# A change to a kernel

A Trainium2 kernel in Tile. Each change is traced through the code before it is run; then its result is given, and at the end why.

## The inputs

From the reference program:

~~~python
D_MODEL = 2048
BATCH = 1
SEQ = 256
DEPTH = 2
N_HEADS = 8
HEAD_DIM = 128
ATTN_W = N_HEADS * HEAD_DIM
CONV_CH = D_MODEL // 2
CONV_K = 31
FFN_HIDDEN = ((8 * D_MODEL // 3 + 255) // 256) * 256
PLE_DIM = 256
Q_BLOCK = 128
EPS = 1e-6
IN_COLS = 2 * CONV_CH + 3 * ATTN_W + N_HEADS + 2 * D_MODEL
NEG_INF = -1e30
kernel_name = "hybrid_conformer_fox_gated_trunk"
_drawn_inputs = setup_inputs
def setup_inputs(seed: int = 0) -> dict:
    key = jax.random.key(seed)
    ks = jax.random.split(key, 20)
    f32 = jnp.float32
    def w(k, shape, fan_in):
        return jax.random.normal(k, shape, f32) * (fan_in ** -0.5)
    def gain(k, shape):
        return 1.0 + 0.02 * jax.random.normal(k, shape, f32)
    return {
        "x": jax.random.normal(ks[0], (BATCH, SEQ, D_MODEL), f32),
        "p": jax.random.normal(ks[1], (DEPTH, BATCH, SEQ, PLE_DIM), f32),
        "norm_mix_g": gain(ks[2], (DEPTH, D_MODEL)),
        "w_in": w(ks[3], (DEPTH, D_MODEL, IN_COLS), D_MODEL),
        "b_forget": 2.0 + 0.1 * jax.random.normal(ks[4], (DEPTH, N_HEADS), f32),
        "conv_w": w(ks[5], (DEPTH, CONV_K, CONV_CH), CONV_K),
        "conv_b": 0.02 * jax.random.normal(ks[6], (DEPTH, CONV_CH), f32),
        "conv_ln_g": gain(ks[7], (DEPTH, CONV_CH)),
        "conv_ln_b": 0.02 * jax.random.normal(ks[8], (DEPTH, CONV_CH), f32),
        "w_conv_out": w(ks[9], (DEPTH, CONV_CH, D_MODEL), CONV_CH),
        "w_attn_out": w(ks[10], (DEPTH, ATTN_W, D_MODEL), ATTN_W),
        "w_out": w(ks[11], (DEPTH, D_MODEL, D_MODEL), D_MODEL),
        "norm_ffn_g": gain(ks[12], (DEPTH, D_MODEL)),
        "w_gate_up": w(ks[13], (DEPTH, D_MODEL, 2 * FFN_HIDDEN), D_MODEL),
        "w_down": w(ks[14], (DEPTH, FFN_HIDDEN, D_MODEL), FFN_HIDDEN),
        "norm_ple_g": gain(ks[15], (DEPTH, D_MODEL)),
        "w_ple_gate": w(ks[16], (DEPTH, D_MODEL, D_MODEL), D_MODEL),
        "w_ple_proj": w(ks[17], (DEPTH, PLE_DIM, D_MODEL), PLE_DIM),
        "final_g": gain(ks[18], (D_MODEL,)),
    }
def setup_inputs(seed=0):
    import zlib
    import numpy as np
    out = dict(_drawn_inputs(seed))
    spreads = {}
    factors = {'norm_mix_g': 4.308,
     'b_forget': 3.949,
     'conv_b': 3.081,
     'conv_ln_g': 5.787,
     'conv_ln_b': 6.8,
     'norm_ffn_g': 3.315,
     'norm_ple_g': 8.0,
     'final_g': 2.844}
    for name, (base, spread) in spreads.items():
        noise = np.random.default_rng([zlib.crc32(name.encode()), seed]).standard_normal(out[name].shape)
        drawn = base * np.exp(spread * noise) if base else spread * noise
        out[name] = __import__('jax').numpy.asarray(drawn.astype(out[name].dtype))
    for name, factor in factors.items():
        out[name] = (out[name] * factor).astype(out[name].dtype)
    return out
~~~

## The kernel

This version passes the check below.

~~~python
import math
from collections import deque
from contextlib import ExitStack
import concourse.bass as bass
import concourse.tile as tile
from concourse import mybir
from concourse._compat import with_exitstack
from concourse.masks import make_identity
F32 = mybir.dt.float32
F32R = mybir.dt.float32r
AF = mybir.ActivationFunctionType
ALU = mybir.AluOpType
AX = mybir.AxisListType
P = 128
D = 2048
S = 256
L = 2
H = 8
HD = 128
CH = 1024
CK = 31
FF = 5632
EPS = 1e-6
NEG = -1e30
KD = D // P
KC = CH // P
N4 = D // 512
NV = 3 * KD + KC * CK + 3 * KC
FFN_PARTS = (3, 4, 4)
PAIRS = 28
WARM = 14
RAWS = 8
CONV = 7
PAUSE = 2 * CONV, lambda: None
GLU, VALUE, KEY, QUERY, GATE_A, GATE_B = (0, 2), (4, 5), (6, 8), (7, 9), 10, 14
@with_exitstack
def trunk(ctx, tc, xT, xR, pT, wI, wF, wC, wA, wOut, wGU, wD, wPG, wPP, vec, bF, gF, out):
    nc = tc.nc
    pool = lambda name, bufs, **kw: ctx.enter_context(tc.tile_pool(name=name, bufs=bufs, **kw))
    const = pool("const", 1)
    pairs = pool("pairs", PAIRS)
    raws = pool("raws", RAWS)
    whs = pool("whs", 5)
    wls = pool("wls", 5)
    tmps = pool("tmps", 4)
    keep = pool("keep", 2)
    pmm = pool("pmm", 2, space=bass.MemoryType.PSUM)
    pms = pool("pms", 4, space=bass.MemoryType.PSUM)
    act, dve, pe = nc.scalar, nc.vector, nc.tensor
    uid = iter(range(1 << 30))
    def pair(dtype=F32):
        return pairs.tile([P, 2, 512], dtype, tag="pair", name=f"pair{next(uid)}")
    def tmp():
        return tmps.tile([P, 512], F32, tag="tmp", name=f"tmp{next(uid)}")
    def small(n=2):
        return keep.tile([P, 16], F32, tag="small", name=f"small{next(uid)}", bufs=8)[:, :n]
    def bank_mm():
        return pmm.tile([P, 2, 512], F32, tag="mm", name=f"mm{next(uid)}")
    def bank_ms():
        return pms.tile([P, 512], F32, tag="ms", name=f"ms{next(uid)}")
    turns = deque()
    tasks = deque()
    background = deque()
    credit = [0]
    def run():
        for _ in range(len(turns)):
            turns.popleft()()
        if tasks:
            tasks.popleft()()
    def fill(n):
        credit[0] += n
        while background and credit[0] > 0:
            cost, op = background.popleft()
            credit[0] -= cost
            op()
        if not background:
            credit[0] = 0
    xt = const.tile([P, 2, D], F32, tag="xt", name="xt")
    vecs = const.tile([P, L * NV], F32, tag="vecs", name="vecs")
    bfs = const.tile([P, L, H], F32, tag="bfs", name="bfs")
    ident = const.tile([P, P], F32, tag="ident", name="ident")
    make_identity(nc, ident)
    ones = const.tile([P, P], F32, tag="ones", name="ones")
    nc.gpsimd.memset(ones, 1.0)
    inv_c = const.tile([P, 1], F32, tag="inv_c", name="inv_c")
    nc.gpsimd.memset(inv_c, 1.0 / CH)
    mean_c = const.tile([P, P], F32, tag="mean_c", name="mean_c")
    nc.gpsimd.memset(mean_c, 1.0 / CH)
    mhalf = const.tile([P, 2], F32, tag="mhalf", name="mhalf")
    nc.gpsimd.memset(mhalf, -0.5)
    upper = const.tile([P, S], F32, tag="upper", name="upper")
    nc.gpsimd.memset(upper, 1.0)
    nc.gpsimd.affine_select(
        out=upper[:, :P], in_=upper[:, :P], compare_op=ALU.is_ge, fill=0.0, base=0,
        pattern=[[1, P]], channel_multiplier=-1,
    )
    cmask = const.tile([P, S], F32, tag="cmask", name="cmask")
    nc.gpsimd.memset(cmask, 0.0)
    nc.gpsimd.affine_select(
        out=cmask[:, P:], in_=cmask[:, P:], compare_op=ALU.is_ge, fill=NEG, base=0,
        pattern=[[-1, P]], channel_multiplier=1,
    )
    nident = const.tile([P, P], F32R, tag="nident", name="nident")
    lf = const.tile([P, 2, P], F32, tag="lf", name="lf")
    nc.gpsimd.memset(lf, 0.0)
    def fetch(src):
        raw = raws.tile([P, 2, 512], F32, tag="raw", name=f"raw{next(uid)}")
        nc.sync.dma_start(raw.rearrange("p k n -> p (k n)"), src)
        return raw
    def split(raw):
        h = whs.tile([P, 2, 512], F32R, tag="wh", name=f"wh{next(uid)}")
        l = wls.tile([P, 2, 512], F32R, tag="wl", name=f"wl{next(uid)}")
        act.activation(h, raw, AF.Copy)
        dve.tensor_tensor(l, raw, h.bitcast(F32), op=ALU.subtract)
        recent[0] = h
        return h, l
    recent = [None]
    def fetch_first(src):
        parts = []
        keep = tc.keep_in_program_order
        for half in range(2):
            raw = raws.tile([P, 2, 512], F32, tag="raw", name=f"raw{next(uid)}")
            h = whs.tile([P, 2, 512], F32R, tag="wh", name=f"wh{next(uid)}")
            l = wls.tile([P, 2, 512], F32R, tag="wl", name=f"wl{next(uid)}")
            c = half * 1024
            if half == 0:
                for k in range(2):
                    nc.scalar.dma_start(raw[:, k, :], src[:, k * 512 : (k + 1) * 512])
                warm()
                load_x(0, 2, 4)
            else:
                nc.sync.dma_start(raw.rearrange("p k n -> p (k n)"), src[:, c : c + 1024])
            for k in range(2):
                keep(act.activation(h[:, k, :], raw[:, k, :], AF.Copy))
                keep(dve.tensor_tensor(l[:, k, :], raw[:, k, :], h[:, k, :].bitcast(F32), op=ALU.subtract))
                take(0, 2 * half + k, 2 * half + k + 1, keep)
            parts.append((h, l))
        return parts
    class Sum:
        def __init__(self, n, bank):
            self.n, self.left, self.bank = n, n, bank
        @property
        def t(self):
            return self.bank()
        def add(self, xh, xl, wh, wl):
            start = self.left == self.n
            self.left -= 1
            pe.matmul(self.t, lhsT=xh, rhs=wh, start=start, stop=False)
            pe.matmul(self.t, lhsT=xh, rhs=wl, start=False, stop=False)
            pe.matmul(self.t, lhsT=xl, rhs=wh, start=False, stop=self.left == 0)
    def once(make):
        made = []
        def get():
            if not made:
                made.append(make())
            return made[0]
        return get
    def sums_of_blocks(n1, n2=None):
        t = once(bank_mm)
        return t, Sum(n1, lambda: t()[:, 0, :]), Sum(n1 if n2 is None else n2, lambda: t()[:, 1, :])
    def plain(sums, xs, k0, parts, blocks=range(2)):
        h, l = parts
        for kk in range(2):
            for b in blocks:
                xh, xl = xs[k0 + kk]
                sums[b].add(xh(b), xl(b), h[:, kk, :], l[:, kk, :])
    def await_x(xs, ks):
        while not all(k in xs for k in ks):
            assert turns or tasks
            run()
    def chunk(groups, xs, first=False):
        n = sum(len(ks) for _, ks in groups)
        if n == 2:
            sums = [Sum(n, once(bank_ms)) for _ in range(2)]
        else:
            t, *sums = sums_of_blocks(n)
        for src, ks in groups:
            if first:
                parts = fetch_first(src)
                first = False
            else:
                parts = [split(fetch(src[:, o * 512 : (o + 2) * 512])) for o in range(0, len(ks), 2)]
            await_x(xs, ks)
            for j, p in enumerate(parts):
                plain(sums, xs, ks[2 * j], p)
            run()
            fill(CONV)
        return t() if n > 2 else [b.t for b in sums]
    def fast_chunks(fast, w1, w2, xs, ks, first, by_block=None):
        nf, nk = 2 * len(fast), 4 * len(ks)
        p1, q5, q6, q7 = (Sum(nf, once(bank_ms)) for _ in range(4))
        c1, c11, c12 = sums_of_blocks(nf + nk)
        c2, c21, c22 = sums_of_blocks(nf + nk, nk)
        if by_block is not None:
            c22 = Sum(nk, once(bank_ms))
        left = deque()
        for w, sums in ((w1, (c11, c12)), (w2, (c21, c22))):
            for g, k0 in enumerate(ks):
                for half in range(2):
                    left.append((w[len(fast) + g][:, half * 1024 : (half + 1) * 1024], sums, k0 + 2 * half))
        state = dict(quiet=True)
        def go(n=1):
            for _ in range(n):
                src, sums, k0 = left.popleft()
                parts = split(fetch(src))
                await_x(xs, (k0, k0 + 1))
                plain(sums, xs, k0, parts)
                if not state["quiet"]:
                    fill(CONV // 2 + len(left) % 2)
                    run()
        def product(to, operand, raw):
            h, l = split(raw)
            xh, xl = operand
            for kk in range(2):
                to.add(xh(kk), xl(kk), h[:, kk, :], l[:, kk, :])
        add = lambda o, a, b: dve.tensor_tensor(o, a, b, op=ALU.add)
        sub = lambda o, a, b: dve.tensor_tensor(o, a, b, op=ALU.subtract)
        u1, u2 = pair(), pair()
        for g, f in enumerate(fast):
            a11, sm = fetch(w1[g][:, :1024]), fetch(w2[g][:, :1024])
            nc.gpsimd.dma_start(sm.rearrange("p k n -> p (k n)"), w1[g][:, :1024], accum_op=ALU.add)
            a22, a12 = fetch(w2[g][:, 1024:]), fetch(w1[g][:, 1024:])
            product(p1, f(B11), a11)
            product(c21, f(N4X), a22)
            go()
            product(c11, f(B21), a12)
            if len(left) > 2 * len(ks):
                go()
            if nk == 8 and len(fast) == 1:
                run()
            product(q7, f(T3), sm)
            add(sm, sm, a22)
            product(q6, f(T2), sm)
            sub(a11, sm, a11)
            product(q5, f(M1), a11)
            add(a12, a12, sm)
            product(c12, f(B22), a12)
        act.activation(u1[:, 0, :], p1.t, AF.Copy)
        sub(u1[:, 1, :], u1[:, 0, :], q6.t)
        add(u2[:, 0, :], u1[:, 1, :], q7.t)
        add(u1[:, 1, :], u1[:, 1, :], q5.t)
        add(u2[:, 1, :], u2[:, 0, :], q5.t)
        state["quiet"] = False
        go(len(left) - 2 * len(ks))
        add(u1, u1, c1())
        first(u1)
        if by_block is None:
            go(len(left))
            sub(u2, c2(), u2)
            return u2
        go(len(left) - 4)
        held = [(split(fetch(src)), k0) for src, _, k0 in left]
        for b, c in enumerate((c21, c22)):
            for parts, k0 in held:
                plain([c, c], xs, k0, parts, [b])
            sub(u2[:, b, :], c.t, u2[:, b, :])
            by_block(b, u2)
    def by_four(w, n=N4):
        return [(w[g], range(4 * g, 4 * g + 4)) for g in range(n)]
    def halves(o, src, scale=None, done=lambda op: op):
        hi, lo = o[..., :S], o[..., S:]
        if scale is None:
            act.activation(hi, src, AF.Copy)
            dve.tensor_tensor(lo, src, hi.bitcast(F32), op=ALU.subtract)
        else:
            done(act.activation(hi, src, AF.Copy, scale=scale))
            done(dve.scalar_tensor_tensor(lo, src, scale, hi.bitcast(F32), op0=ALU.mult, op1=ALU.subtract))
    def turned(src):
        for half in range(2):
            pt = bank_ms()
            for kk in range(2):
                for b in range(2):
                    c = (2 * half + kk) * P
                    pe.transpose(pt[:, kk * S + b * P : kk * S + (b + 1) * P], src(b)[:, c : c + P], ident)
            yield half, pt.rearrange("p (k s) -> p k s", k=2)
    def by_blocks(o):
        return (lambda b: o[:, b * P : (b + 1) * P]), (lambda b: o[:, S + b * P : S + (b + 1) * P])
    B11, B12, B21, B22, M1, T2, T3, N4X = range(8)
    class Fast:
        def __init__(self):
            self.f = None
        def take(self, half, pt, gains=None):
            src = pt.rearrange("p k (b s) -> p b k s", b=2)
            if half == 0:
                self.f = [pair().rearrange("p a (n k s) -> p (a n) k s", n=2, k=2) for _ in range(2)]
            to = self.f[0][:, 2 * half : 2 * half + 2]
            if gains is None:
                act.activation(to, src, AF.Copy)
            else:
                for kk in range(2):
                    act.activation(to[:, :, kk, :], src[:, :, kk, :], AF.Copy, scale=gains[kk])
            if half == 1:
                self.make()
        def make(self):
            f = lambda n: self.f[n // 4][:, n % 4]
            sub = lambda o, a, b, op: dve.tensor_tensor(f(o), f(a), f(b), op=op)
            sub(M1, B11, B12, ALU.subtract)
            sub(T2, M1, B22, ALU.add)
            sub(T3, B22, B12, ALU.subtract)
            sub(N4X, B21, T2, ALU.subtract)
            self.h, self.l = [], []
            for t in self.f:
                h, l = (pair(F32R).rearrange("p a b -> p (a b)") for _ in range(2))
                t = t.rearrange("p n k s -> p (n k s)")
                act.activation(h, t, AF.Copy)
                dve.tensor_tensor(l, t, h.bitcast(F32), op=ALU.subtract)
                self.h.append(h.rearrange("p (n k s) -> p n k s", n=4, k=2))
                self.l.append(l.rearrange("p (n k s) -> p n k s", n=4, k=2))
            self.f = None
        def __call__(self, which):
            h, l = self.h[which // 4][:, which % 4], self.l[which // 4][:, which % 4]
            return (lambda kk: h[:, kk, :]), (lambda kk: l[:, kk, :])
        def column_tiles(self):
            for k in range(4):
                j, kk = divmod(k, 2)
                yield (
                    lambda b, j=j, kk=kk: self.h[0][:, 2 * j + b, kk, :],
                    lambda b, j=j, kk=kk: self.l[0][:, 2 * j + b, kk, :],
                )
        def both(self):
            for k in range(4):
                j, kk = divmod(k, 2)
                yield self.h[0][:, 2 * j : 2 * j + 2, kk, :], self.l[0][:, 2 * j : 2 * j + 2, kk, :]
    def operand(xs, k0, src, fast=None):
        for half, pt in turned(src):
            if fast is not None:
                fast.take(half, pt)
                continue
            o = pair(F32R)
            halves(o, pt)
            for kk in range(2):
                xs[k0 + 2 * half + kk] = by_blocks(o[:, kk, :])
        if fast is not None:
            xs.update(zip(range(k0, k0 + 4), fast.column_tiles()))
    class Norm:
        def __init__(self, gcol, fast=0):
            self.gcol, self.xs, self.tiles = gcol, {}, {}
            self.fast = [Fast() for _ in range(fast)]
            self.ss = small(8)
        def gain(self, k):
            return vecs[:, self.gcol + k : self.gcol + k + 1]
        def squares(self, n, blocks=range(2)):
            for b in blocks:
                act.activation(
                    tmp(), xt[:, b, n * 512 : (n + 1) * 512], AF.Square,
                    accum_out=self.ss[:, b * 4 + n : b * 4 + n + 1],
                )
        def turn(self, n):
            for half, pt in turned(lambda b: xt[:, b, n * 512 : (n + 1) * 512]):
                if n < len(self.fast):
                    self.fast[n].take(half, pt, [self.gain(4 * n + 2 * half + kk) for kk in range(2)])
                    if half == 1:
                        self.xs.update(zip(range(4 * n, 4 * n + 4), self.fast[n].column_tiles()))
                    continue
                o = pair(F32R)
                for kk in range(2):
                    k = 4 * n + 2 * half + kk
                    halves(o[:, kk, :], pt[:, kk, :], self.gain(k))
                    self.tiles[k] = o[:, kk, :]
                    self.xs[k] = by_blocks(self.tiles[k])
        def finish(self, blocks=2, b=0):
            if b == 0:
                self.rt = keep.tile([P, 2], F32, tag="rt", name=f"rt{next(uid)}", bufs=3)
            ms = small(blocks)
            ss = self.ss[:, 4 * b : 4 * (b + blocks)]
            dve.tensor_reduce(ms, ss.rearrange("p (b n) -> p b n", b=blocks), axis=AX.X, op=ALU.add)
            dve.tensor_scalar(ms, ms, 1.0 / D, EPS, op0=ALU.mult, op1=ALU.add)
            nc.gpsimd.tensor_tensor(self.rt[:, b : b + blocks], ms, mhalf[:, :blocks], op=ALU.pow)
        def r(self, b):
            return self.rt[:, b : b + 1]
    def advance(norm, n):
        norm.squares(n)
        turns.append(lambda: norm.turn(n))
        if n == N4 - 1:
            norm.finish()
    def rstd_c(q):
        ps = [bank_ms() for _ in range(2)]
        ms = small()
        for b in range(2):
            pe.matmul(ps[b][:, :1], lhsT=q[:, b * P : (b + 1) * P], rhs=inv_c, start=True, stop=True)
        for b in range(2):
            dve.tensor_scalar(ms[:, b : b + 1], ps[b][:, :1], EPS, None, op0=ALU.add)
        rt = small()
        nc.gpsimd.tensor_tensor(rt, ms, mhalf, op=ALU.pow)
        ps2 = bank_ms()
        dg = tmp()
        dve.tensor_scalar(dg[:, :P], ident, rt[:, 0:1], None, op0=ALU.mult)
        act.activation(dg[:, P:S], ident, AF.Copy, scale=rt[:, 1:2])
        pe.matmul(ps2[:, :S], lhsT=ones, rhs=dg[:, :S], start=True, stop=True)
        rb = keep.tile([P, S], F32, tag="lsum", name=f"rb{next(uid)}", bufs=1)
        act.activation(rb, ps2[:, :S], AF.Copy)
        return rb
    norm = Norm(0)
    xin = [pair() for _ in range(4)]
    def load_x(q, lo=0, hi=4):
        nc.sync.dma_start(
            xin[q].rearrange("p a b -> p (a b)")[:, lo * S : hi * S],
            xT[:, 4 * q + lo : 4 * q + hi, :].rearrange("p k s -> p (k s)"),
        )
    def take(q, lo=0, hi=4, done=lambda op: op):
        for k in range(lo, hi):
            if k % 2 == 0:
                o = pair(F32R)
                norm.tiles[4 * q + k], norm.tiles[4 * q + k + 1] = o[:, 0, :], o[:, 1, :]
            norm.xs[4 * q + k] = by_blocks(norm.tiles[4 * q + k])
            halves(
                norm.tiles[4 * q + k], xin[q].rearrange("p a b -> p (a b)")[:, k * S : (k + 1) * S],
                norm.gain(4 * q + k), done,
            )
    nc.sync.dma_start(vecs[:, :KD], vec[:, :KD])
    load_x(0, 0, 2)
    def warm():
        act.activation(small(), ones[:, :2], AF.Copy)
        t = bank_ms()
        for _ in range(WARM):
            pe.matmul(t[:, :P], lhsT=ones, rhs=ones, start=True, stop=True)
    def early():
        norm.fast = [Fast() for _ in range(2)]
        for q, f in enumerate(norm.fast):
            for j in range(2):
                f.take(
                    j, xin[q][:, j, :].rearrange("p (k s) -> p k s", k=2),
                    [norm.gain(4 * q + 2 * j + kk) for kk in range(2)],
                )
            norm.xs.update(zip(range(4 * q, 4 * q + 4), f.column_tiles()))
    def rest(q):
        def go():
            take(q)
            load_x(q + 1) if q < 3 else None
            turns.append(rest(q + 1) if q < 3 else lambda: late(0))
        return go
    def late(b):
        if b < 2:
            act.activation(xt[:, b, :1], recent[0][:, 0, :1], AF.Copy)
            nc.sync.dma_start(xt[:, b, :], xR[:, b, :])
            turns.append(lambda: late(b + 1))
            return
        if b == 2:
            nc.sync.dma_start(vecs[:, KD:], vec[:, KD:])
            nc.sync.dma_start(bfs, bF.rearrange("l h -> (l h)").partition_broadcast(P))
        for n in range(N4):
            norm.squares(n, [b - 2])
        if b == 2:
            turns.append(lambda: late(3))
            return
        norm.finish()
        turns.append(early)
    for i in range(L):
        base = i * NV
        g_ffn, g_ple, c_w = base + KD, base + 2 * KD, base + 3 * KD
        c_b = c_w + KC * CK
        c_lg, c_lb = c_b + KC, c_b + 2 * KC
        col = lambda n: vecs[:, n : n + 1]
        def project(c, first=False):
            return chunk(by_four(wI[i, c]), norm.xs, first)
        u, cv = [], []
        def conv_ops(cs):
            for j in range(CK):
                for c in cs:
                    def op(c=c, j=j):
                        w = col(c_w + c * CK + j)
                        if j == 0:
                            dve.tensor_scalar(
                                cv[c], u[c][:, :S], w, col(c_b + c), op0=ALU.mult, op1=ALU.add
                            )
                        else:
                            dve.scalar_tensor_tensor(
                                cv[c], u[c][:, j : j + S], w, cv[c], op0=ALU.mult, op1=ALU.add,
                            )
                    yield 1, op
        def conv_in(hh, us):
            for half, pt in turned(lambda b: us[:, b, :]):
                for kk in range(2):
                    c = len(u)
                    uc = pairs.tile([P, 2, 512], F32, tag="pair", name=f"pair{next(uid)}") if c % 3 == 0 else None
                    if uc is not None:
                        conv_in.tile = uc.rearrange("p a b -> p (a b)")
                    uc = conv_in.tile[:, (c % 3) * 320 : (c % 3) * 320 + CK - 1 + S]
                    nc.gpsimd.memset(uc[:, : CK - 1], 0.0)
                    act.activation(uc[:, CK - 1 :], pt[:, kk, :], AF.Copy)
                    u.append(uc)
                    if c % 4 == 0:
                        conv_in.out = pair()
                    cv.append(conv_in.out[:, (c % 4) // 2, (c % 2) * S : (c % 2 + 1) * S])
                c = len(u)
                background.extend(conv_ops([c - 2, c - 1]))
        for hh in range(2):
            first = i == 0 and hh == 0
            if first:
                turns.append(lambda: (load_x(1), turns.append(rest(1))))
            pa = project(GLU[hh], first)
            at, gt = pair(), pair()
            act.activation(at, pa, AF.Copy)
            pg = project(GLU[hh] + 1)
            for b in range(2):
                act.activation(gt[:, b, :], pg[:, b, :], AF.Sigmoid, scale=norm.r(b))
                dve.scalar_tensor_tensor(
                    at[:, b, :], at[:, b, :], norm.r(b), gt[:, b, :], op0=ALU.mult, op1=ALU.mult
                )
            turns.append(lambda hh=hh, at=at: conv_in(hh, at))
        wf = tmps.tile([P, KD, H], F32, tag="tmp", name=f"wf{next(uid)}")
        nc.sync.dma_start(wf, wF[i].rearrange("p (k h) -> p k h", h=H))
        wfc = tmps.tile([P, KD, 2, H], F32R, tag="tmp", name=f"wfc{next(uid)}")
        act.activation(wfc[:, :, 0, :], wf, AF.Copy)
        dve.tensor_tensor(wfc[:, :, 1, :], wf, wfc[:, :, 0, :].bitcast(F32), op=ALU.subtract)
        fls = tmp()
        chs = keep.tile([P, 512], F32R, tag="chs", name=f"chs{next(uid)}", bufs=1)
        ct = keep.tile([P, 16], F32, tag="ct", name=f"ct{next(uid)}", bufs=1)
        def logits():
            pf = bank_ms()
            lhsT = lambda k: wfc[:, k].rearrange("p a h -> p (a h)")
            for k in range(8, KD):
                pe.matmul(pf[:16, :], lhsT=lhsT(k), rhs=norm.tiles[k], start=(k == 8), stop=False)
            for k, (hi, lo) in enumerate(part for f in norm.fast for part in f.both()):
                pe.matmul(pf[:16, :S], lhsT=lhsT(k), rhs=hi, start=False, stop=False)
                pe.matmul(pf[:16, S:], lhsT=lhsT(k), rhs=lo, start=False, stop=(k == 7))
            act.activation(fls[:16, :], pf[:16, :], AF.Copy)
        def log_forget():
            pf = bank_ms()
            for b in range(2):
                for n in range(2):
                    c = b * 32 + n * 16
                    pe.transpose(
                        pf[:, c : c + 16], fls[:16, n * S + b * P : n * S + (b + 1) * P], ident[:16, :16]
                    )
            fl = small(16)
            dve.tensor_reduce(
                fl.rearrange("p (b h) -> p b h", h=H),
                pf[:, :64].rearrange("p (b m h) -> p b h m", b=2, h=H), axis=AX.X, op=ALU.add,
            )
            for b in range(2):
                dve.scalar_tensor_tensor(
                    fl[:, b * H : (b + 1) * H], fl[:, b * H : (b + 1) * H], norm.r(b), bfs[:, i, :],
                    op0=ALU.mult, op1=ALU.add,
                )
            ab = small(16)
            dve.tensor_scalar(ab, fl, -1.0, None, op0=ALU.mult)
            dve.tensor_tensor(ab, ab, fl, op=ALU.min)
            e = small(16)
            act.activation(e, ab, AF.Exp)
            z = small(16)
            dve.tensor_scalar(z, e, 2.0, None, op0=ALU.add)
            dve.reciprocal(z, z)
            dve.tensor_tensor(z, z, e, op=ALU.mult)
            z2 = small(16)
            dve.tensor_tensor(z2, z, z, op=ALU.mult)
            s = small(16)
            dve.tensor_scalar(s, z2, 1.0 / 17, 1.0 / 15, op0=ALU.mult, op1=ALU.add)
            for m in range(13, 0, -2):
                dve.tensor_tensor(s, s, z2, op=ALU.mult)
                dve.tensor_scalar(s, s, 1.0 / m, None, op0=ALU.add)
            dve.tensor_tensor(s, s, z, op=ALU.mult)
            dve.tensor_scalar(fl, fl, 0.0, None, op0=ALU.min)
            for b in range(2):
                sl = slice(b * H, (b + 1) * H)
                dve.scalar_tensor_tensor(lf[:, b, :H], s[:, sl], -2.0, fl[:, sl], op0=ALU.mult, op1=ALU.add)
        def running_sums():
            pc = bank_ms()
            pe.matmul(pc[:, :S], lhsT=lf[:, 0, :], rhs=upper, start=True, stop=False)
            pe.matmul(pc[:, P:S], lhsT=lf[:, 1, :], rhs=upper[:, :P], start=False, stop=True)
            halves(chs, pc[:, :S])
            pt0 = bank_ms()
            pe.matmul(pt0[:, :H], lhsT=upper[:, :P], rhs=lf[:, 0, :H], start=True, stop=True)
            act.activation(ct[:, :H], pt0[:, :H], AF.Copy)
            pt1 = bank_ms()
            pe.matmul(pt1[:, :H], lhsT=upper[:, P:], rhs=lf[:, 0, :H], start=True, stop=False)
            pe.matmul(pt1[:, :H], lhsT=upper[:, :P], rhs=lf[:, 1, :H], start=False, stop=True)
            act.activation(ct[:, H:], pt1[:, :H], AF.Copy)
        tasks.extend([logits, log_forget, *[lambda: None] * 3, running_sums])
        v = []
        for gq in range(2):
            pv_ = project(VALUE[gq])
            t = pair()
            for b in range(2):
                act.activation(t[:, b, :], pv_[:, b, :], AF.Copy, scale=norm.r(b))
            v.append(t)
        if i == 0:
            act.activation(nident, ident, AF.Copy, scale=-1.0)
        rq = keep.tile([P, 2], F32, tag="rq", name=f"rq{next(uid)}", bufs=1)
        dve.tensor_scalar(rq, norm.rt, 1.0 / math.sqrt(HD), None, op0=ALU.mult)
        kT, qT = {}, {}
        o_att = {}
        o_pairs = {}
        def by_column(c, to, h0, r):
            pp = project(c)
            t = pair()
            for b in range(2):
                act.activation(t[:, b, :], pp[:, b, :], AF.Copy, scale=r[:, b : b + 1])
            def turn():
                for half, pt in turned(lambda b: t[:, b, :]):
                    if half == 0:
                        turn.o = pair()
                    act.activation(turn.o[:, half, :], pt.rearrange("p k s -> p (k s)"), AF.Copy)
                    for kk in range(2):
                        to[h0 + 2 * half + kk] = turn.o[:, half, kk * S : (kk + 1) * S]
            turns.append(turn)
        def scores(hd):
            st = {}
            def sc():
                q, kt = qT[hd], kT[hd]
                st["p"] = tmp()
                for b in range(2):
                    n = (b + 1) * P
                    ps = bank_ms()
                    pe.matmul(ps[:, :n], lhsT=q[:, b * P : n], rhs=kt[:, :n], start=True, stop=False)
                    row = nident[:, hd : hd + 1].to_broadcast([P, P])
                    pe.matmul(ps[:, :n], lhsT=row, rhs=chs[:, S : S + n], start=False, stop=False)
                    pe.matmul(ps[:, :n], lhsT=row, rhs=chs[:, :n], start=False, stop=True)
                    t = st["p"][:, b * P : b * P + n]
                    dve.scalar_tensor_tensor(
                        t, ps[:, :n], ct[:, b * H + hd : b * H + hd + 1],
                        cmask[:, S - n :], op0=ALU.add, op1=ALU.add,
                    )
                    nm = small(3)
                    dve.tensor_reduce(nm[:, 0:1], t, axis=AX.X, op=ALU.max, negate=True)
                    act.activation(t, t, AF.Exp, bias=nm[:, 0:1], accum_out=nm[:, 1:2])
                    dve.reciprocal(nm[:, 2:3], nm[:, 1:2])
                    dve.tensor_scalar(t, t, nm[:, 2:3], None, op0=ALU.mult)
            def tr():
                pr = st["p"]
                pt = bank_ms()
                for n in range(3):
                    pe.transpose(pt[:, n * P : (n + 1) * P], pr[:, n * P : (n + 1) * P], ident)
                tt = tmp()
                act.activation(tt[:, : S + P], pt[:, : S + P], AF.Copy)
                st["t"] = tt
            def pv():
                tt = st["t"]
                po = bank_ms()
                vh = v[hd // 4]
                hs = slice((hd % 4) * HD, (hd % 4 + 1) * HD)
                pe.matmul(po[:, :S], lhsT=vh[:, 0, hs], rhs=tt[:, :S], start=True, stop=False)
                pe.matmul(po[:, P:S], lhsT=vh[:, 1, hs], rhs=tt[:, S : S + P], start=False, stop=True)
                if hd % 2 == 0:
                    o_pairs[hd // 2] = pair(F32R)
                o = o_pairs[hd // 2][:, hd % 2, :]
                halves(o, po[:, :S])
                o_att[hd] = by_blocks(o)
            return sc, tr, pv
        def attend(h0):
            heads = [scores(h0 + n) for n in range(4)]
            for n in range(4 + 2):
                if n >= 2:
                    tasks.append(heads[n - 2][2])
                if 1 <= n <= 4:
                    tasks.append(heads[n - 1][1])
                if n < 4:
                    tasks.append(heads[n][0])
        for hh in range(2):
            by_column(KEY[hh], kT, 4 * hh, norm.rt)
            by_column(QUERY[hh], qT, 4 * hh, rq)
            turns.append(lambda hh=hh: attend(4 * hh))
        o_conv = {}
        def conv_norm():
            sm = tmp()
            yield 1, lambda: dve.tensor_tensor(sm[:, :S], cv[0], cv[1], op=ALU.add)
            for c in range(2, KC):
                yield 1, lambda c=c: dve.tensor_tensor(sm[:, :S], sm[:, :S], cv[c], op=ALU.add)
            yield PAUSE
            ps = bank_ms()
            sq = keep.tile([P, S], F32, tag="lsum", name=f"lsum{next(uid)}", bufs=1)
            def center(c):
                if c == 0:
                    pe.matmul(ps[:, :S], lhsT=mean_c, rhs=sm[:, :S], start=True, stop=True)
                dve.scalar_tensor_tensor(cv[c], ps[:, :S], -1.0, cv[c], op0=ALU.mult, op1=ALU.add)
                if c == 0:
                    act.activation(sq, cv[c], AF.Square)
                else:
                    t = tmp()[:, :S]
                    act.activation(t, cv[c], AF.Square)
                    dve.tensor_tensor(sq, sq, t, op=ALU.add)
            for c in range(KC):
                yield 2, lambda c=c: center(c)
            r = {}
            def stat():
                r["rb"] = rstd_c(sq)
            yield PAUSE
            yield 6, stat
            def finish(c):
                t = cv[c]
                dve.tensor_tensor(t, t, r["rb"], op=ALU.mult)
                z = tmp()[:, :S]
                act.activation(z, t, AF.Sigmoid, scale=col(c_lg + c), bias=col(c_lb + c))
                dve.tensor_scalar(t, t, col(c_lg + c), col(c_lb + c), op0=ALU.mult, op1=ALU.add)
                dve.tensor_tensor(t, t, z, op=ALU.mult)
                if c % 2 == 0:
                    r["o"] = pair(F32R)
                o = r["o"][:, c % 2, :]
                halves(o, t)
                o_conv[c] = by_blocks(o)
            for c in range(KC):
                yield 4, lambda c=c: finish(c)
        def lazy(gen):
            it = gen()
            def step():
                f = next(it, None)
                if f is not None:
                    credit[0] -= f[0]
                    f[1]()
                    background.appendleft((0, step))
            return 0, step
        background.append(lazy(conv_norm))
        def sigmoids(c, nf):
            ts = []
            def gate(t):
                for b in range(2):
                    act.activation(t[:, b, :], t[:, b, :], AF.Sigmoid, scale=norm.r(b))
                ts.append(t)
            gate(fast_chunks(norm.fast[:nf], wI[i, c], wI[i, c + 1], norm.xs, range(4 * nf, KD, 4), gate))
            return ts
        def gated_by(t, pp):
            dve.tensor_tensor(t, t, pp, op=ALU.mult)
        y_att = sigmoids(GATE_B, 2) + sigmoids(GATE_B + 2, 2)
        while tasks:
            run()
        for n in range(N4):
            gated_by(y_att[n], chunk(by_four(wA[i, n], 2), o_att))
        merged = {}
        fast_merged = {0: Fast(), 3: Fast()}
        for n in range(N4):
            if n % 2 == 0:
                gate_a = sigmoids(GATE_A + n, 2)
            if n == 0:
                while background:
                    fill(9)
            t = gate_a[n % 2]
            gated_by(t, chunk(by_four(wC[i, n], 2), o_conv))
            dve.tensor_tensor(t, t, y_att[n], op=ALU.add)
            turns.append(
                lambda n=n, t=t: operand(merged, 4 * n, lambda b: t[:, b, :], fast_merged.get(n))
            )
        def residual(n, acc):
            xc = xt[:, :, n * 512 : (n + 1) * 512]
            dve.tensor_tensor(xc, xc, acc, op=ALU.add)
        norm = Norm(g_ffn, fast=2)
        def onto_x(norm, n):
            def go(y):
                residual(n, y)
                if norm is not None:
                    advance(norm, n)
            return go
        for n in range(0, N4, 2):
            by = (0, 1, 2, 3) if n == 0 else (0, 3, 1, 2)
            onto_x(norm, n + 1)(
                fast_chunks(
                    [fast_merged[g] for g in by[: 1 + n // 2]], *([wOut[i, m][g] for g in by] for m in (n, n + 1)),
                    merged, [4 * g for g in by[1 + n // 2 :]], onto_x(norm, n),
                )
            )
        after = Norm(g_ple, fast=2)
        c0 = 0
        for part, nch in enumerate(FFN_PARTS):
            hid = {}
            fast_hid = [Fast() for _ in range(nch - 2)]
            for c in range(c0, c0 + nch):
                w1, w2 = wGU[i, 2 * c], wGU[i, 2 * c + 1]
                o = pair() if c == 0 else None
                def gate(g):
                    nonlocal o
                    if o is None:
                        o = g
                    for b in range(2):
                        act.activation(o[:, b, :], g[:, b, :], AF.Silu, scale=norm.r(b))
                if c == 0:
                    gate(chunk(by_four(w1), norm.xs))
                    up = chunk(by_four(w2), norm.xs)
                else:
                    nf = 1 if c == c0 else 2
                    up = fast_chunks(norm.fast[:nf], w1, w2, norm.xs, range(4 * nf, KD, 4), gate)
                for b in range(2):
                    dve.scalar_tensor_tensor(
                        o[:, b, :], up[:, b, :], norm.r(b), o[:, b, :], op0=ALU.mult, op1=ALU.mult
                    )
                turns.append(
                    lambda c=c, o=o, hid=hid, fast=fast_hid[c - c0] if c - c0 < len(fast_hid) else None:
                    operand(hid, 4 * c, lambda b: o[:, b, :], fast)
                )
            for n in range(0, N4, 2):
                await_x(hid, (4 * c0,))
                on = after if part == len(FFN_PARTS) - 1 else None
                nf = 1 if n == 0 else len(fast_hid)
                onto_x(on, n + 1)(
                    fast_chunks(
                        fast_hid[:nf], wD[i, n][c0 : c0 + nch], wD[i, n + 1][c0 : c0 + nch], hid,
                        range(4 * (c0 + nf), 4 * (c0 + nch), 4), onto_x(on, n),
                    )
                )
            c0 += nch
            if part == len(FFN_PARTS) - 2:
                pin = tmp().rearrange("p (k s) -> p k s", k=2)
                nc.sync.dma_start(pin, pT[i])
                po = pair(F32R)
                halves(po, pin)
                ps = {k: by_blocks(po[:, k, :]) for k in range(2)}
        norm = after
        last = i == L - 1
        if last:
            gb = [pair().rearrange("p a b -> p (a b)") for _ in range(2)]
            for n in range(2):
                nc.sync.dma_start(gb[n], gF[n * 1024 : (n + 1) * 1024].partition_broadcast(P))
        after = Norm(0 if last else (i + 1) * NV, fast=0 if last else 2)
        e = []
        def embed(n, y, blocks):
            xc = xt[:, blocks, n * 512 : (n + 1) * 512]
            for b in range(2)[blocks]:
                act.activation(y[:, b, :], y[:, b, :], AF.Sigmoid, scale=norm.r(b))
            y = y[:, blocks, :]
            dve.tensor_tensor(y, y, e[n][:, blocks, :], op=ALU.mult)
            dve.tensor_tensor(xc, xc, y, op=ALU.add)
            for b in range(2)[blocks]:
                if last:
                    after.squares(n, [b])
                    if n == N4 - 1:
                        after.finish(1, b)
                    xb = xt[:, b, n * 512 : (n + 1) * 512]
                    dve.tensor_tensor(xb, xb, gb[n // 2][:, (n % 2) * 512 : (n % 2 + 1) * 512], op=ALU.mult)
        def embedded(n):
            def go(y):
                embed(n, y, slice(0, 2))
                if not last:
                    advance(after, n)
            return go
        def end(b, y):
            embed(N4 - 1, y, slice(b, b + 1))
            for o in range(0, D, 512):
                xc = xt[:, b, o : o + 512]
                if o % 1024 == 0:
                    dve.tensor_scalar(xc, xc, after.r(b), None, op0=ALU.mult)
                    nc.sync.dma_start(out[:, b, o : o + 512], xc)
                else:
                    act.activation(xc, xc, AF.Copy, scale=after.r(b))
                    nc.scalar.dma_start(out[:, b, o : o + 512], xc)
        for n in range(0, N4, 2):
            for m in range(2):
                e.append(pair())
                for b, t in enumerate(chunk([(wPP[i, n + m], range(2))], ps)):
                    act.activation(e[n + m][:, b, :], t, AF.Copy)
            ending = last and n == N4 - 2
            y = fast_chunks(
                norm.fast[: 1 + n // 2], wPG[i, n], wPG[i, n + 1], norm.xs, range(4 + 2 * n, KD, 4), embedded(n),
                by_block=end if ending else None,
            )
            if not ending:
                embedded(n + 1)(y)
        norm = after
def kernel(**inputs):
    import numpy as np
    import concourse.bacc as bacc
    from concourse.bass_utils import run_bass_kernel_spmd
    a = {k: np.asarray(v) for k, v in inputs.items()}
    def chunks(w):
        kk, n = w.shape
        return w.reshape(kk // 512, 4, P, n // 512, 512).transpose(3, 0, 2, 1, 4).reshape(n // 512, kk // 512, P, 2048)
    def cols(v):
        return v.reshape(-1, P).T
    wI, wF, wC, wA, wOut, wGU, wD, wPG, wPP, vec = ([] for _ in range(10))
    for i in range(L):
        w = a["w_in"][i]
        c = lambda lo: chunks(w[:, lo : lo + 512])[0]
        wI.append(np.stack(
            [c(lo) for lo in (0, 1024, 512, 1536, 4096, 4608, 3072, 2048, 3584, 2560)]
            + [c(5128 + 512 * n) for n in range(8)]
        ))
        wF.append(w[:, 5120:5128].reshape(KD, P, H).transpose(1, 0, 2).reshape(P, KD * H))
        wC.append(chunks(a["w_conv_out"][i]))
        wA.append(chunks(a["w_attn_out"][i]))
        wOut.append(chunks(a["w_out"][i]))
        gu = chunks(a["w_gate_up"][i])
        wGU.append(np.stack([gu[: FF // 512], gu[FF // 512 :]], 1).reshape(gu.shape))
        wD.append(chunks(a["w_down"][i]))
        wPG.append(chunks(a["w_ple_gate"][i]))
        wPP.append(a["w_ple_proj"][i].reshape(2, P, N4, 512).transpose(2, 1, 0, 3).reshape(N4, P, 1024))
        vec += [cols(a["norm_mix_g"][i]), cols(a["norm_ffn_g"][i]), cols(a["norm_ple_g"][i])]
        vec.append(a["conv_w"][i].reshape(CK, KC, P).transpose(2, 1, 0).reshape(P, KC * CK))
        vec += [cols(a["conv_b"][i]), cols(a["conv_ln_g"][i]), cols(a["conv_ln_b"][i])]
    x = a["x"].reshape(S, D)
    arrays = {
        "xT": x.reshape(S, KD, P).transpose(2, 1, 0),
        "xR": x.reshape(2, P, D).transpose(1, 0, 2),
        "pT": a["p"].reshape(L, S, 2, P).transpose(0, 3, 2, 1),
        "wI": np.stack(wI), "wF": np.stack(wF), "wC": np.stack(wC), "wA": np.stack(wA),
        "wOut": np.stack(wOut), "wGU": np.stack(wGU), "wD": np.stack(wD),
        "wPG": np.stack(wPG), "wPP": np.stack(wPP),
        "vec": np.concatenate(vec, 1), "bF": a["b_forget"], "gF": a["final_g"],
    }
    arrays = {f"in_{k}_dram": np.ascontiguousarray(v) for k, v in arrays.items()}
    nc = bacc.Bacc("TRN2", target_bir_lowering=False, num_devices=1, dynamic_dma_scratch_size=4096)
    args = [
        nc.dram_tensor(k, v.shape, mybir.dt.from_np(v.dtype), kind="ExternalInput").ap()
        for k, v in arrays.items()
    ]
    args.append(nc.dram_tensor("out_0_dram", (P, 2, D), F32, kind="ExternalOutput").ap())
    with tile.TileContext(nc) as tc:
        trunk(tc, *args)
    r = run_bass_kernel_spmd(nc, [arrays], core_ids=[0])
    got = r.results[0]["out_0_dram"]
    return np.ascontiguousarray(got.transpose(1, 0, 2).reshape(1, S, D))
~~~

## The check

Each version is built for the chip and then run in the instruction-level simulator with its race detector on. The run must end, and the outputs must be finite and agree with the reference within bounds. A version can fail by a data race, a semaphore race, a deadlock, NaN or inf, wrong values, a read of memory that it has not written, or a refusal by the build. The simulator fills memory that was never written with NaN and refuses most reads of bytes that still belong to an earlier tile. Tile gives a tile its slot at its first write; tiles of one tag take their slots in the order in which the code first writes them, while other ready work may be reordered; a deadlock over slots is found when the kernel is built.

## Change 1, to the kernel above

~~~diff
--- before.py
+++ after.py
@@ -215,7 +215,6 @@
                 to.add(xh(kk), xl(kk), h[:, kk, :], l[:, kk, :])
         add = lambda o, a, b: dve.tensor_tensor(o, a, b, op=ALU.add)
         sub = lambda o, a, b: dve.tensor_tensor(o, a, b, op=ALU.subtract)
-        u1, u2 = pair(), pair()
         for g, f in enumerate(fast):
             a11, sm = fetch(w1[g][:, :1024]), fetch(w2[g][:, :1024])
             nc.gpsimd.dma_start(sm.rearrange("p k n -> p (k n)"), w1[g][:, :1024], accum_op=ALU.add)
@@ -235,6 +234,7 @@
             product(q5, f(M1), a11)
             add(a12, a12, sm)
             product(c12, f(B22), a12)
+        u1, u2 = pair(), pair()
         act.activation(u1[:, 0, :], p1.t, AF.Copy)
         sub(u1[:, 1, :], u1[:, 0, :], q6.t)
         add(u2[:, 0, :], u1[:, 1, :], q7.t)
@@ -765,7 +765,7 @@
                     gate(chunk(by_four(w1), norm.xs))
                     up = chunk(by_four(w2), norm.xs)
                 else:
-                    nf = 1 if c == c0 else 2
+                    nf = 2
                     up = fast_chunks(norm.fast[:nf], w1, w2, norm.xs, range(4 * nf, KD, 4), gate)
                 for b in range(2):
                     dve.scalar_tensor_tensor(
@@ -778,7 +778,7 @@
             for n in range(0, N4, 2):
                 await_x(hid, (4 * c0,))
                 on = after if part == len(FFN_PARTS) - 1 else None
-                nf = 1 if n == 0 else len(fast_hid)
+                nf = len(fast_hid)
                 onto_x(on, n + 1)(
                     fast_chunks(
                         fast_hid[:nf], wD[i, n][c0 : c0 + nch], wD[i, n + 1][c0 : c0 + nch], hid,
@@ -837,7 +837,7 @@
                     act.activation(e[n + m][:, b, :], t, AF.Copy)
             ending = last and n == N4 - 2
             y = fast_chunks(
-                norm.fast[: 1 + n // 2], wPG[i, n], wPG[i, n + 1], norm.xs, range(4 + 2 * n, KD, 4), embedded(n),
+                norm.fast, wPG[i, n], wPG[i, n + 1], norm.xs, (8, 12), embedded(n),
                 by_block=end if ending else None,
             )
             if not ending:
~~~

### Trace

1. The diff, hunk by hunk.
 - `u1, u2 = pair(), pair()` moves below the loop over `fast`; tag "pair", 28 slots.
 - Gate/up: `nf = 1 if c == c0 else 2` becomes `nf = 2`; changes `fast`, `ks` and the Sum counts.
 - Down projection: `nf = 1 if n == 0 else len(fast_hid)` becomes `nf = len(fast_hid)`; same objects, over `hid`.
 - PLE gate: `norm.fast[: 1 + n // 2]` and `range(4 + 2 * n, KD, 4)` become `norm.fast` and `(8, 12)`.

2. Moving `u1, u2`. A slot is taken at first write, and the first write of `u1` is `act.activation(u1[:, 0, :], p1.t, AF.Copy)`, after the loop in both versions. `u2` is first written by the `add` two lines later. Nothing in the loop names either tile. The hunk only renumbers names; closed.

3. Gate/up with `nf = 2`. For `c == 0` the `chunk` branch runs, so only c = 3 and c = 7 change. There `ks = (8, 12)`, `nf` inside is 4 and `nk` is 8. `c11` gets 2 adds per fast group (4) plus 4 trips of `plain` with 2 each (8): 12, matching `sums_of_blocks(nf + nk)`. `left` starts at 8; the tests `len(left) > 4` see 7 and 5, leaving 4, so `go(0)` precedes `first(u1)`. Is any key of `norm.xs` missing, so that `await_x` would run a turn inside the loop? No: part 0 has already consumed all sixteen through `chunk(by_four(w1), norm.xs)`. Closed.

4. Down projection. Part 0 has `nch = 3`, so `len(fast_hid)` is 1 and both formulas give 1. Parts 1 and 2 have `nch = 4`, so `fast_hid` has 2 entries and n = 0 changes. Take part 1, c0 = 3: `ks = (20, 24)`.
 Which turns are still pending? Each chunk queues its `operand` turn after its `fast_chunks`. In the next chunk the final `go(len(left))`, with `quiet` False, calls `run()`. So c = 3, 4, 5 are turned, while the turn of c = 6 (keys 24..27) is still queued. `await_x(hid, (4 * c0,))` finds key 12 and runs nothing.

5. The n = 0 call by hand. `left` for w1 holds k0 = 20, 22, 24, 26, then w2 likewise.
 - First group: `product(p1, ...)`, `go()` with 20, `product(c11, ...)`, 7 > 4 so `go()` with 22, then `q7`, `q6`, `q5`. The special `run()` needs `len(fast) == 1` and is skipped. The four Sums made by `once(bank_ms)` now hold all four slots of `pms` (`pool("pms", 4, ...)`).
 - Second group: `product(p1, ...)`, then `go()` with k0 = 24. Key 24 is absent, so `await_x` calls `run()`, which emits `operand(hid, 24, ...)`; c - c0 = 3 is outside `fast_hid`, so `fast` is None.
 That turn does `pt = bank_ms()`, transposes, `o = pair(F32R)` and `halves(o, pt)`.

6. Can `pt` get a slot? One of `p1`, `q5`, `q6`, `q7` must be released first. `p1` is complete, and its reader is `act.activation(u1[:, 0, :], p1.t, AF.Copy)`. Could Tile hoist that read ahead of the transpose? It is the first write of `u1`, a tile of tag "pair". In code order `o` of the turn is first written before `u1`, and tiles of one tag are first written in that order. `o` is written from `pt`.
 The ring is therefore: `pt` waits for the slot of `p1`; that release waits for the write of `u1`; `u1` comes after `o` in its tag; `o` waits for `pt`.
 The other banks give no way out: `q6` is read by `sub(u1[:, 1, :], u1[:, 0, :], q6.t)`, which needs `u1`. `q7` is read into `u2` from `u1`, and `q5` is added to `u1`. Moreover their second-group products are issued later still.

7. Does the earlier value avoid this? With one fast group, `ks` starts at 16 and the two quiet `go()` calls use k0 = 16 and 18, already present. Key 24 is reached only after the four banks' readers have been written. The asymmetry at n = 0 was load-bearing. Part 2 repeats the ring with c0 = 7.

8. PLE gate. The last `onto_x(after, 3)` queues `turn(3)`; the two-bank `chunk` for `wPP` calls `run()` after its `plain`, with two `pms` slots left for `turned`. So every key of `norm.xs` exists before `fast_chunks`, and `norm.fast` has two made entries. For n = 2 the values equal the old ones, so `by_block` sees the same `left`. Closed.

9. Weighing. Three places close. The down projection closes a ring over `pms` slots and the order of tag "pair", independent of timing, first met in layer 0, part 1, n = 0. A slot cycle is found when the kernel is built, before any value is computed. The forecast is a deadlock.

Verdict before the run: it deadlocks (chance of passing: 4 in 100).

### Result

The version deadlocked.

~~~text
DeadlockException: Deadlock detected!
Tile ms1634_8309 (needed by I-8310, InstMatmult from kernel.py::274) is waiting for a slot of tag 'ms' of pool 'pms' (bufs=4); all of that tag's slots are held by ms1599_8163, ms1614_8232, ms1617_8244, ms1620_8256.
Tile wh1663_8473 (needed by I-8475, InstActivation from kernel.py::113) is waiting for a slot of tag 'wh' of pool 'whs' (bufs=5); all of that tag's slots are held by wh1632_8305, wh1638_8337, wh1641_8349, wh1649_8398, wh1660_8455.
Tile raw1696_8617 (needed by I-8618, InstDMACopy from kernel.py::108) is waiting for a slot of tag 'raw' of pool 'raws' (bufs=8); all of that tag's slots are held by raw1662_8471, raw1665_8491, raw1666_8493, raw1667_8496, raw1668_8498, raw1675_8522, raw1681_8551, raw1695_8615.
If the tiles on a line above must be live at the same time, raise bufs= for their tag or give some of them another tag.
  line 893, in kernel: with tile.TileContext(nc) as tc:
~~~

## Trying a fix

Steps 5 and 6 found this ring: ms1634, wanted at line 274, is the turn's `pt`; ms1599, ms1614, ms1617 and ms1620 are `p1`, `q7`, `q6`, `q5`. The repair can run that turn before the product banks open; awaiting every `hid` key first keeps `nf = len(fast_hid)`.

~~~diff
--- before.py
+++ after.py
@@ -777,5 +777,5 @@
                 )
             for n in range(0, N4, 2):
-                await_x(hid, (4 * c0,))
+                await_x(hid, range(4 * c0, 4 * (c0 + nch)))
                 on = after if part == len(FFN_PARTS) - 1 else None
                 nf = len(fast_hid)
~~~

The last `operand` turn now takes its two `pms` banks while no product sum is open, so no `await_x` inside the down projection can call it. The risk is tag "pair": in part 1, 12 tiles of `norm`, 12 of `hid` and `u1`, `u2` make 26, or 27 with one being freed, against 28. The gate/up and PLE changes had all keys in place, but the deadlock hid their values and checks. Chance of passing: 87 in 100.

The patched version passed the check.

The patch cures the fault: the run ended with correct values, although the patched version was not run on a chip. Both down-projection calls keep `len(fast_hid)` fast groups, and nothing of the change is given up. What goes is the freedom to emit the last `operand` turn inside the n = 0 call, part 0 included. A wait at the top of `fast_chunks` would be another place, but it was not tried. No hunk was tested alone.

## Why change 1 failed

The deciding rule, printed with the check, is that tiles of one tag are first written in code order. A bank whose reader first-writes a "pair" tile therefore cannot be released before an earlier "pair" tile that itself waits for a bank.

Before the change, the `run()` after the first unquiet trip, k0 = 20 in part 1, emitted the turn, when the four banks' readers were already written.

On a chip. The build stops while the instructions are being ordered, so no program exists and nothing reaches a chip.

The trace in hindsight. Steps 4 to 6 decided it, and they hold: the queued turn, the trip that reaches k0 = 24, and the ring from `pt` through `o` and `u1` to `p1`.

Step 6's added remark that the second-group q products "are issued later still" holds in code order, but the ring does not need it: the readers behind `u1` alone hold those banks.

The patched version keeps the moved `u1, u2`, the gate/up `nf = 2` and the PLE change, so its pass bears out steps 2, 3 and 8 for the simulator. Step 7's repeat of the ring in part 2 was not shown by a run, since the build stopped at the first one and the patch covers both.

To carry over. When a change adds products before the readers of held PSUM banks, find which queued turn `await_x` would emit in between. The ring closes when two things hold together: the turn needs a slot of those banks' tag while none is free, and the release of every held bank waits for the turn, here because its reader first-writes, or reads from, a tile that comes after the turn's output in the same tag. Then run the turn before all the slots are taken. With a slot left free, as in step 8, or with one bank whose readers do not wait for the turn, this ring does not close.
